# A change to a kernel

A Trainium2 kernel in Tile for eight cores. Each change is traced through the code before it is run; then its result is given, and at the end why.

## The inputs

From the reference program:

~~~python
D_MODEL = 2048
BATCH = 1
SEQ = 512
DEPTH = 1
HEAD_DIM = 128
HEADS_PER_GROUP = 4
ATTN_GROUPS = ((128, 1), (512, 4), (2048, 16))
N_ATTN_HEADS = HEADS_PER_GROUP * len(ATTN_GROUPS)
ATTN_OUT_WIDTH = HEADS_PER_GROUP * HEAD_DIM
HQ = N_ATTN_HEADS * HEAD_DIM
SSM_WIDTH = D_MODEL // 2
SSM_GROUP = 16
SSM_GROUPS = SSM_WIDTH // SSM_GROUP
SSM_STATE = 64
D_FF = -(-8 * D_MODEL // (3 * 256)) * 256
IN_SIZES = (HQ, HQ, HQ, SSM_WIDTH, D_MODEL, D_MODEL)
IN_WIDTH = sum(IN_SIZES)
IN_SPLITS = tuple(int(i) for i in np.cumsum(IN_SIZES)[:-1])
EPS = 1e-6
DT_MIN = 1e-3
DT_MAX = 1e-1
kernel_name = 'hybrid_dilated_attn_s5_gated'
_drawn_inputs = setup_float32
def setup_float32(seed: int = 0) -> dict:
    key = jax.random.key(0)
    ks = jax.random.split(key, 24)
    def nrm(k, shape, scale):
        return jax.random.normal(k, shape, jnp.float32) * scale
    def gain(k, n):
        return 1.0 + 0.02 * jax.random.normal(k, (DEPTH, n), jnp.float32)
    g, p, c = SSM_GROUPS, SSM_STATE, SSM_GROUP
    return {
        'x': nrm(ks[0], (BATCH, SEQ, D_MODEL), 1.0),
        'norm_mix_pre': gain(ks[1], D_MODEL),
        'w_in': nrm(ks[2], (DEPTH, D_MODEL, IN_WIDTH), D_MODEL ** -0.5),
        'w_attn_up': nrm(ks[3], (DEPTH, ATTN_OUT_WIDTH, D_MODEL), ATTN_OUT_WIDTH ** -0.5),
        'ssm_a_re': -0.5 + 0.01 * jax.random.normal(ks[4], (DEPTH, g, p), jnp.float32),
        'ssm_a_im': jnp.pi * jnp.arange(p, dtype=jnp.float32)[None, None, :] + 0.01 * jax.random.normal(ks[5], (DEPTH, g, p), jnp.float32),
        'ssm_log_dt': jax.random.uniform(ks[6], (DEPTH, g), jnp.float32, math.log(DT_MIN), math.log(DT_MAX)),
        'ssm_b_re': nrm(ks[7], (DEPTH, g, p, c), (2 * c) ** -0.5),
        'ssm_b_im': nrm(ks[8], (DEPTH, g, p, c), (2 * c) ** -0.5),
        'ssm_c_re': nrm(ks[9], (DEPTH, g, c, p), (2 * p) ** -0.5 * 4.0),
        'ssm_c_im': nrm(ks[10], (DEPTH, g, c, p), (2 * p) ** -0.5 * 4.0),
        'ssm_d': nrm(ks[11], (DEPTH, SSM_WIDTH), 1.0),
        'w_glu_v': nrm(ks[12], (DEPTH, SSM_WIDTH, D_MODEL), SSM_WIDTH ** -0.5),
        'w_glu_g': nrm(ks[13], (DEPTH, SSM_WIDTH, D_MODEL), SSM_WIDTH ** -0.5),
        'w_out': nrm(ks[14], (DEPTH, D_MODEL, D_MODEL), D_MODEL ** -0.5),
        'norm_mix_post': gain(ks[15], D_MODEL),
        'norm_ffn_pre': gain(ks[16], D_MODEL),
        'w_ffn_gate': nrm(ks[17], (DEPTH, D_MODEL, D_FF), D_MODEL ** -0.5),
        'w_ffn_up': nrm(ks[18], (DEPTH, D_MODEL, D_FF), D_MODEL ** -0.5),
        'w_ffn_down': nrm(ks[19], (DEPTH, D_FF, D_MODEL), D_FF ** -0.5),
        'norm_ffn_post': gain(ks[20], D_MODEL),
    }
def setup_float32(seed=0):
    import zlib
    import numpy as np
    out = dict(_drawn_inputs(seed))
    spreads = {}
    factors = {'ssm_a_re': 8.0, 'norm_mix_post': 3.352, 'norm_ffn_pre': 3.499, 'norm_ffn_post': 4.975}
    for name, (base, spread) in spreads.items():
        noise = np.random.default_rng([zlib.crc32(name.encode()), seed]).standard_normal(out[name].shape)
        drawn = base * np.exp(spread * noise) if base else spread * noise
        out[name] = __import__('jax').numpy.asarray(drawn.astype(out[name].dtype))
    for name, factor in factors.items():
        out[name] = (out[name] * factor).astype(out[name].dtype)
    return out
def setup_inputs():
    return {k: jnp.asarray(v).astype(jnp.bfloat16) for k, v in setup_float32(0).items()}
~~~

## The kernel

This version passes the check below. Parts that the changes do not touch are left out, as marked.

~~~python
import math
import concourse.bass as bass
from concourse import mybir
BF = mybir.dt.bfloat16
F32 = mybir.dt.float32
I32 = mybir.dt.int32
ALU = mybir.AluOpType
AF = mybir.ActivationFunctionType
AX = mybir.AxisListType
CORES = ("core_a", "core_b", "hbm")
GROUPS = [list(range(8))]
EPS = 1e-6
NEG = -1.0e30
ROUND = 12582912.0
def input_shard_spec():
    col = (None, None, CORES)
    return {
        "w_attn_up": col,
        "w_glu_v": col,
        "w_glu_g": col,
        "w_out": col,
        "w_ffn_gate": col,
# ... lines 23 to 33 left out
    }
def bc(ap, pos, n):
    shape = list(ap.shape)
    return ap.unsqueeze(pos).broadcast_to(shape[:pos] + [n] + shape[pos:])
def kernel(tc, ins, outs):
    nc = tc.nc
    V, A, G, T, S = nc.vector, nc.scalar, nc.gpsimd, nc.tensor, nc.sync
# ... lines 41 to 43 left out
    pid_g = G.partition_id()
    def rows(w):
        return w[0].rearrange("(k p) n -> p k n", p=128)
    def mm(o, l, r, st, sp):
        T.matmul(o, lhsT=l, rhs=r, start=st, stop=sp, skip_group_check=True)
    with (
        tc.sbuf_pool(name="const", bufs=1) as cp,
        tc.sbuf_pool(name="map", bufs=1) as mp,
        tc.psum_pool(name="acc", bufs=5) as accp,
        tc.psum_pool(name="aux", bufs=3) as auxp,
    ):
        def acc(name):
            return accp.tile([128, 512], F32, name=name, tag="acc")
        def aux(name, dtype=F32):
            return auxp.tile([128, 512 if dtype == F32 else 1024], dtype, name=name, tag="aux")
        ident = cp.tile([128, 128], BF, name="ident")
        identf = cp.tile([128, 128], F32, name="identf")
        onesf = cp.tile([128, 128], F32, name="onesf")
        onesb = cp.tile([128, 1], BF, name="onesb")
        nhalf = cp.tile([128, 4], F32, name="nhalf")
        V.memset(identf[:], 0.0)
        G.affine_select(out=identf[:], in_=identf[:], pattern=[[-1, 128]], compare_op=ALU.not_equal,
                        fill=1.0, base=0, channel_multiplier=1)
        V.tensor_copy(out=ident[:], in_=identf[:])
        V.memset(onesf[:], 1.0)
        V.memset(onesb[:], 1.0)
        V.memset(nhalf[:], -0.5)
        def at(shape, off, name, dtype=BF):
            return mp.tile(shape, dtype, name=name, offset=off)
        O_XG, O_X16, O_QK, O_W8, O_W4 = 16384, 32768, 57344, 81920, 90112
        O_WUP, O_GL, O_ATT, O_TA, O_C = 94208, 96256, 104448, 108544, 112640
        CH = 5632
# ... lines 76 to 78 left out
        x_own = at([128, 16, 256], O_X16 + 16384, "x_own")
        wk = [at([128, 16, 128], O_QK + o, "wk%d" % g) for g, o in enumerate((0, 8192, 12288))]
        wq = [at([128, 16, 128], O_QK + o, "wq%d" % g) for g, o in enumerate((4096, 16384, 20480))]
        wga = at([128, 16, 256], O_W8, "wga")
        wu_in = at([128, 16, 128], O_W4, "wu_in")
# ... lines 84 to 89 left out
        xown_f = cp.tile([128, 2, 512], BF, name="xown_f")
        xgo = cp.tile([128, 2, 512], BF, name="xgo")
        y_own = cp.tile([128, 512], BF, name="y_own")
        att_own = cp.tile([128, 256], BF, name="att_own")
        gna = cp.tile([16, 128], BF, name="gna")
        gns = cp.tile([34, 128], BF, name="gns")
        gT = cp.tile([128, 64], F32, name="gT")
        gg = cp.tile([128, 16], F32, name="gg")
        gfp = cp.tile([128, 256], BF, name="gfp")
        ssq = cp.tile([128, 4], F32, name="ssq")
        r_ct = cp.tile([128, 4], F32, name="r_ct")
        rb = cp.tile([128, 512], F32, name="rb")
        x2tok = cp.tile([128, 4, 256], BF, name="x2tok")
        with tc.sbuf_pool(name="ph1", bufs=1) as p1:
# ... lines 104 to 106 left out
            ar1 = p1.tile([8, 2, 64], BF, name="ar1")
            arow = p1.tile([8, 2, 2, 64], BF, name="arow")
            lrow = p1.tile([8, 1], BF, name="lrow")
            Bt = p1.tile([128, 2, 4, 16], BF, name="Bt")
            cr1 = p1.tile([128, 2, 64], BF, name="cr1")
            crow = p1.tile([128, 2, 2, 64], BF, name="crow")
            drow = p1.tile([128, 1], BF, name="drow")
            def load_x(i):
                S.dma_start(out=x_tok[:, :, i * 512:(i + 1) * 512], in_=xs[:, :, i * 512:(i + 1) * 512])
            def norm_rows(nm):
                return ins[nm][0].rearrange("(k p) -> k p", p=128)
            load_x(0)
# ... lines 119 to 133 left out
            S.dma_start(out=gns[32:34, :], in_=ins["norm_mix_post"][0, bass.ds(pid_s * 256, 256)].rearrange("(k p) -> k p", p=128))
            def head(t, base):
                return wv_in[:, :, bass.ds(base + h_s * 128, 128)]
            S.dma_start(out=wga[:], in_=wv_in[:, :, bass.ds(5632 + pid_s * 256, 256)])
# ... lines 138 to 152 left out
            Zb = p1.tile([128, 8, 2, 4, 32], BF, name="Zb")
            WC = p1.tile([128, 2, 9, 4, 32], BF, name="WC")
            KD = p1.tile([128, 8, 128], BF, name="KD")
# ... lines 156 to 161 left out
            cid = p1.tile([128, 2, 8], I32, name="cid")
            cidf = p1.tile([128, 2, 8], F32, name="cidf")
            hp = p1.tile([128, 2], F32, name="hp")
# ... lines 165 to 170 left out
            def f4(name, *shape):
                return p1.tile([128] + list(shape), F32, name=name)
            def w4(name, *shape, dtype=F32):
                return p1.tile([128] + list(shape), dtype, name=name, tag="t2k", bufs=6)
            lrowb = p1.tile([8, 128], BF, name="lrowb")
            V.tensor_copy(out=lrowb[:], in_=lrow[:].broadcast_to([8, 128]))
            V.tensor_copy(out=arow[:], in_=bc(ar1[:], 2, 2))
            V.tensor_copy(out=crow[:], in_=bc(cr1[:], 2, 2))
            pps = aux("pps", BF)
            for ri in range(2):
                T.transpose(pps[:, ri * 8:ri * 8 + 8], arow[:, ri].rearrange("g d p -> g (d p)"), ident[0:8, 0:8])
            T.transpose(pps[:, 16:24], lrowb[:], ident[0:8, 0:8])
            for ri in range(2):
                T.transpose(pps[:, 128 + ri * 128:256 + ri * 128], crow[:, ri].rearrange("g d p -> g (d p)"), ident[:])
            prm = f4("prm", 3, 4)
            Cs = f4("Cs", 2, 4, 16)
            pv3 = pps[:, 0:24].rearrange("p (t q s) -> p t q s", t=3, s=2)
            cv = pps[:, 128:384].rearrange("p (r q s c) -> p r q s c", r=2, q=4, s=2)
            for s in range(2):
                h0 = slice(s * 64, s * 64 + 64)
                V.tensor_copy(out=prm[h0], in_=pv3[h0, :, :, s])
                for ri in range(2):
                    V.tensor_copy(out=Cs[h0, ri], in_=cv[h0, ri, :, s, :])
            lre, lim = prm[:, 0, :], prm[:, 1, :]
            sqj = p1.tile([128, 512], BF, name="sqj")
            sst = p1.tile([128, 4, 4], F32, name="sst")
            for kb in range(4):
                for k2 in range(2):
                    k0 = kb * 4 + k2 * 2
                    tp = aux("tp", BF)
                    tpv = tp[:].rearrange("p (a b) -> p a b", a=2)
                    for kk in range(2):
                        for r in range(4):
                            ct = 2 * (r & 1) + (r >> 1)
                            T.transpose(tpv[:, kk, ct * 128:(ct + 1) * 128],
                                        x_tok[:, r, (k0 + kk) * 128:(k0 + kk + 1) * 128], ident[:])
                    if k2 == 1 and kb >= 1:
                        A.activation(out=xT[:, k0:k0 + 2, :], in_=tpv, func=AF.Copy)
                    else:
                        V.tensor_copy(out=xT[:, k0:k0 + 2, :], in_=tpv)
                    for kk in range(2):
                        (G if k2 == 0 and kk == 1 else V).tensor_scalar(out=xg[:, k0 + kk, :], in0=xT[:, k0 + kk, :],
                                        scalar1=gT[:, k0 + kk:k0 + kk + 1], scalar2=0.0,
                                                                        op0=ALU.mult, op1=ALU.add)
                G.tensor_copy(out=x_own[:, kb * 4:kb * 4 + 4, :],
                              in_=xg[:, kb * 4:kb * 4 + 4, bass.ds(par_g * 256, 256)])
                for r in range(4):
                    ct = 2 * (r & 1) + (r >> 1)
                    A.activation(out=sqj[:], in_=x_tok[:, r, kb * 512:(kb + 1) * 512], func=AF.Square,
                                 accum_out=sst[:, ct, kb:kb + 1])
            V.tensor_reduce(out=ssq[:], in_=sst[:], axis=AX.X, op=ALU.add)
            V.tensor_scalar(out=r_ct[:], in0=ssq[:], scalar1=1.0 / 2048, scalar2=EPS, op0=ALU.mult, op1=ALU.add)
            G.tensor_tensor(out=r_ct[:], in0=r_ct[:], in1=nhalf[:], op=ALU.pow)
            dg = p1.tile([128, 4, 128], F32, name="dg", tag="t2k", bufs=6)
# ... lines 225 to 229 left out
            rb_own = p1.tile([128, 256], F32, name="rb_own")
            r_own = p1.tile([128, 2], F32, name="r_own")
# ... lines 232 to 236 left out
            u_t = p1.tile([128, 512], BF, name="u_t")
# ... lines 238 to 240 left out
            def gate(w, dst, nm):
                for j in range(2):
                    gp = acc(nm)
                    for k in range(16):
                        mm(gp[:], w[:, k, j * 128:(j + 1) * 128], xg[:, k, :], k == 0, k == 15)
                    gtmp = p1.tile([128, 512], F32, name="gtmp", bufs=2)
                    V.tensor_tensor(out=gtmp[:], in0=gp[:], in1=rb[:], op=ALU.mult)
                    A.activation(out=dst[:, j, :], in_=gtmp[:], func=AF.Tanh, scale=0.5)
# ... lines 249 to 253 left out
            sl = p1.tile([128, 3], F32, name="sl")
# ... lines 255 to 260 left out
            pmask = p1.tile([128, 4], F32, name="pmask")
            G.memset(pmask[:], 0.0)
            for q in range(4):
                G.memset(pmask[q * 32:(q + 1) * 32, q:q + 1], 1.0)
            d0i = w4("d0i", 512, dtype=I32)
            d1i = p1.tile([128, 128], I32, name="d1i")
            d0 = w4("d0", 512)
            d1 = f4("d1", 128)
            G.iota(d0i[:], pattern=[[-1, 2], [-2, 2], [-4, 128]], base=0, channel_multiplier=4)
            G.iota(d1i[:], pattern=[[-4, 128]], base=0, channel_multiplier=4)
            V.tensor_copy(out=d0[:], in_=d0i[:])
            V.tensor_copy(out=d1[:], in_=d1i[:])
            bias = f4("bias", 2, 768)
            e0, e1 = w4("e0", 512), w4("e1", 512)
            for t in range(2):
                V.tensor_scalar(out=e0[:], in0=d0[:], scalar1=hp[:, 1:2], scalar2=2.0 * t, op0=ALU.add, op1=ALU.add)
                V.scalar_tensor_tensor(out=e1[:], in0=e0[:], scalar=-128.0, in1=e0[:], op0=ALU.add, op1=ALU.mult)
                V.tensor_scalar(out=e1[:], in0=e1[:], scalar1=0.5, scalar2=NEG, op0=ALU.is_gt, op1=ALU.mult)
                V.scalar_tensor_tensor(out=bias[:, t, 0:512], in0=e0[:], scalar=sl[:, 0:1], in1=e1[:], op0=ALU.mult, op1=ALU.add)
            m1, m2 = f4("m1", 128), f4("m2", 128)
            d1m = p1.tile([128, 128], I32, name="d1m")
            V.tensor_scalar(out=m1[:], in0=d1[:], scalar1=-0.5, scalar2=NEG, op0=ALU.is_lt, op1=ALU.mult)
# ... lines 283 to 285 left out
            V.tensor_tensor(out=m2[:], in0=m2[:], in1=m1[:], op=ALU.add)
            V.scalar_tensor_tensor(out=bias[:, 0, 640:768], in0=d1[:], scalar=sl[:, 2:3], in1=m2[:], op0=ALU.mult, op1=ALU.add)
            G.tensor_copy(out=bias[:, 1, 512:768], in_=bias[:, 0, 512:768])
            V.tensor_copy(out=xown_f[:], in_=xT[:, bass.ds(pid_v * 2, 2), :])
            for j in range(2):
                V.tensor_scalar(out=xgo[:, j, :], in0=xown_f[:, j, :], scalar1=gT[:, 48 + j:49 + j], scalar2=None, op0=ALU.mult)
            dt = f4("dt", 4)
            A.activation(out=dt[:], in_=prm[:, 2, :], func=AF.Exp)
            ar, ai = f4("ar", 4), f4("ai", 4)
            V.tensor_tensor(out=ar[:], in0=lre, in1=dt[:], op=ALU.mult)
            V.scalar_tensor_tensor(out=ai[:], in0=lim, scalar=1.0 / (2 * math.pi), in1=dt[:], op0=ALU.mult, op1=ALU.mult)
            kki = p1.tile([128, 4, 9], I32, name="kki")
            kkf = f4("kkf", 4, 9)
            nni = p1.tile([128, 4, 64], I32, name="nni")
            nnf = f4("nnf", 4, 64)
            G.iota(kki[:], pattern=[[0, 4], [1, 9]], base=0, channel_multiplier=0)
            G.iota(nni[:], pattern=[[0, 4], [1, 64]], base=0, channel_multiplier=0)
            V.tensor_copy(out=kkf[:], in_=kki[:])
            V.tensor_copy(out=nnf[:], in_=nni[:])
            mag = f4("mag", 4, 9)
            V.tensor_tensor(out=mag[:], in0=kkf[:], in1=bc(ar[:], 2, 9), op=ALU.mult)
            A.activation(out=mag[:], in_=mag[:], func=AF.Exp)
            fr = w4("fr", 2, 4, 73)
            tmp = w4("tmp", 2, 4, 73)
            V.tensor_tensor(out=fr[:, 0, :, 0:9], in0=kkf[:], in1=bc(ai[:], 2, 9), op=ALU.mult)
            a8 = f4("a8", 4)
            a8r = f4("a8r", 4)
            V.tensor_scalar(out=a8[:], in0=ai[:], scalar1=8.0, scalar2=None, op0=ALU.mult)
            V.tensor_scalar(out=a8r[:], in0=a8[:], scalar1=ROUND, scalar2=ROUND, op0=ALU.add, op1=ALU.subtract)
            V.tensor_tensor(out=a8[:], in0=a8[:], in1=a8r[:], op=ALU.subtract)
            V.tensor_tensor(out=fr[:, 0, :, 9:73], in0=nnf[:], in1=bc(a8[:], 2, 64), op=ALU.mult)
            V.tensor_scalar(out=tmp[:, 0], in0=fr[:, 0], scalar1=ROUND, scalar2=ROUND, op0=ALU.add, op1=ALU.subtract)
            V.tensor_tensor(out=fr[:, 0], in0=fr[:, 0], in1=tmp[:, 0], op=ALU.subtract)
            V.tensor_scalar(out=fr[:, 1], in0=fr[:, 0], scalar1=0.25, scalar2=None, op0=ALU.add)
            V.tensor_scalar(out=tmp[:, 1], in0=fr[:, 1], scalar1=ROUND, scalar2=ROUND, op0=ALU.add, op1=ALU.subtract)
            V.tensor_tensor(out=fr[:, 1], in0=fr[:, 1], in1=tmp[:, 1], op=ALU.subtract)
            sc = f4("sc", 2, 4, 73)
            A.activation(out=sc[:], in_=fr[:], func=AF.Sin, scale=2 * math.pi * (1 - 1e-7))
            Lre, Lim = f4("Lre", 4, 9), f4("Lim", 4, 9)
            V.tensor_tensor(out=Lre[:], in0=mag[:], in1=sc[:, 1, :, 0:9], op=ALU.mult)
            V.tensor_tensor(out=Lim[:], in0=mag[:], in1=sc[:, 0, :, 0:9], op=ALU.mult)
            ssn, csn = sc[:, 0, :, 9:73], sc[:, 1, :, 9:73]
            cc2 = f4("cc2", 2, 4, 64)
            rho = f4("rho", 2, 4, 64)
            ssneg = f4("ssneg", 4, 64)
            for ri in range(2):
                G.tensor_copy(out=cc2[:, ri], in_=csn)
                V.tensor_copy(out=rho[:, ri], in_=bc(mag[:, :, 8], 2, 64))
            V.memset(rho[:, :, :, 0:1], 0.0)
            V.tensor_scalar(out=ssneg[:], in0=ssn, scalar1=-1.0, scalar2=None, op0=ALU.mult)
            w1, w2, w3, den = f4("w1", 4), f4("w2", 4), f4("w3", 4), f4("den", 4)
            wre, wim = f4("wre", 4), f4("wim", 4)
            V.tensor_tensor(out=w1[:], in0=lre, in1=lre, op=ALU.mult)
            V.tensor_tensor(out=w2[:], in0=lim, in1=lim, op=ALU.mult)
            V.tensor_tensor(out=den[:], in0=w1[:], in1=w2[:], op=ALU.add)
            V.reciprocal(den[:], den[:])
            V.tensor_scalar(out=w3[:], in0=Lre[:, :, 1], scalar1=-1.0, scalar2=None, op0=ALU.add)
            V.tensor_tensor(out=w1[:], in0=w3[:], in1=lre, op=ALU.mult)
            V.tensor_tensor(out=w2[:], in0=Lim[:, :, 1], in1=lim, op=ALU.mult)
            V.tensor_tensor(out=w1[:], in0=w1[:], in1=w2[:], op=ALU.add)
            V.tensor_tensor(out=wre[:], in0=w1[:], in1=den[:], op=ALU.mult)
            V.tensor_tensor(out=w1[:], in0=Lim[:, :, 1], in1=lre, op=ALU.mult)
            V.tensor_tensor(out=w2[:], in0=w3[:], in1=lim, op=ALU.mult)
            V.tensor_tensor(out=w1[:], in0=w1[:], in1=w2[:], op=ALU.subtract)
            V.tensor_tensor(out=wim[:], in0=w1[:], in1=den[:], op=ALU.mult)
            Bb = f4("Bb", 2, 4, 16)
            b1, b2 = f4("b1", 4, 16), f4("b2", 4, 16)
            V.tensor_tensor(out=b1[:], in0=Bt[:, 0], in1=bc(wre[:], 2, 16), op=ALU.mult)
            V.tensor_tensor(out=b2[:], in0=Bt[:, 1], in1=bc(wim[:], 2, 16), op=ALU.mult)
            V.tensor_tensor(out=Bb[:, 0], in0=b1[:], in1=b2[:], op=ALU.subtract)
            V.tensor_tensor(out=b1[:], in0=Bt[:, 1], in1=bc(wre[:], 2, 16), op=ALU.mult)
            V.tensor_tensor(out=b2[:], in0=Bt[:, 0], in1=bc(wim[:], 2, 16), op=ALU.mult)
# ... lines 358 to 374 left out
            WBT = p1.tile([128, 8, 2, 128], BF, name="WBT")
# ... lines 376 to 393 left out
            QT = p1.tile([128, 3, 256], BF, name="QT")
            KT0 = p1.tile([128, 512], BF, name="KT0")
            KT12 = p1.tile([128, 2, 256], BF, name="KT12")
            V0 = p1.tile([128, 4, 128], BF, name="V0")
            V12 = p1.tile([128, 2, 256], BF, name="V12")
# ... lines 399 to 401 left out
            V.tensor_tensor(out=KT0[:], in0=ps[:], in1=rb[:], op=ALU.mult)
            def own(w, dst, nm):
                p = acc(nm)
                for k in range(16):
                    mm(p[:, 0:256], w[:, k, :], x_own[:, k, :], k == 0, k == 15)
                V.tensor_tensor(out=dst, in0=p[:, 0:256], in1=rb_own[:], op=ALU.mult)
# ... lines 408 to 413 left out
            with tc.collective(replica_groups=GROUPS, shared_outs=[y_all[:], att_all[:]], sems=2) as cc:
# ... lines 415 to 431 left out
                Sx = p1.tile([128, 2, 4, 65], BF, name="Sx")
# ... lines 433 to 454 left out
                for t in range(2):
# ... lines 456 to 463 left out
                    mx = p1.tile([128, 1], F32, name="mx", bufs=2)
                    V.tensor_reduce(out=mx[:], in_=s_[:], axis=AX.X, op=ALU.max, negate=True)
                    P_ = p1.tile([128, 768], BF, name="P_", bufs=2)
                    sm = p1.tile([128, 1], F32, name="sm", bufs=2)
# ... lines 468 to 473 left out
                    PT = p1.tile([128, 768], BF, name="PT", bufs=2)
                    A.activation(out=PT[:], in_=pt[:, 0:768], func=AF.Copy)
                    for j in range(6):
                        vl = V0[:, j, :] if j < 4 else V12[:, t, (j - 4) * 128:(j - 3) * 128]
                        mm(ops_[:, tt], vl, PT[:, j * 128:(j + 1) * 128], j == 0, j == 5)
                V.tensor_copy(out=att_own[:], in_=ops_[:, 0:256])
                inc = cc.remote_dma_broadcast_einops(att_all[:], att_own[:], remote_sem=cc.sems[1], repeat="R p f -> S p R f")
                cc.wait_inc(cc.sems[1], inc, acquire=[att_all[:]])
                yps = aux("yps")
                yv = yps[:].rearrange("p (n i) -> p n i", i=8)
                uv = u_t[:].rearrange("p (n i) -> p n i", i=8)
                for k in range(8):
                    mm(yv[:, :, k:8], KD[:, k, :], uv[:, :, 0:8 - k], k == 0, False)
                for q in range(4):
                    for ri in range(2):
                        for i in range(8):
                            mm(yv[q * 32:(q + 1) * 32, :, i], WC[:, ri, i + 1, q, :], Sx[:, ri, q, 0:64], False, ri == 1)
                A.activation(out=y_own[:].rearrange("c (p b i) -> c p b i", p=2, b=2),
                             in_=yps[:].rearrange("c (i b p) -> c p b i", b=2, p=2), func=AF.Gelu_apprx_tanh)
                inc = cc.remote_dma_broadcast_einops(y_all[:], y_own[:], remote_sem=cc.sems[0], repeat="R p f -> S p R f")
                cc.wait_inc(cc.sems[0], inc, acquire=[y_all[:]])
                gate(wgs, ts_, "gsp")
                for k in range(16):
                    G.tensor_scalar(out=xT[:, k, :], in0=xT[:, k, :], scalar1=gT[:, 32 + k:33 + k], scalar2=0.0, op0=ALU.mult, op1=ALU.add)
        with tc.sbuf_pool(name="ph2", bufs=1, reuse_waits="tile") as p2:
            wout = at([128, 16, 256], O_QK, "wout")
            wdh = at([128, 4, 256], O_X16 + 4 * CH, "wdh")
            wh = at([128, 16, 2, 64], O_W4, "wh")
            dn = ins["w_ffn_down"][0].rearrange("(r f) n -> r f n", r=8)
            chunks = []
            for i, off in enumerate((O_C, O_C + CH, O_X16, O_X16 + CH, O_X16 + 2 * CH, O_X16 + 3 * CH, O_QK + 16384, O_XG)):
                chunks.append(at([128, 4, 704], off, "wc%d" % i))
            def wgt(k):
                return chunks[2 * (k // 4)][:, k % 4]
            def wut(k):
                return chunks[2 * (k // 4) + 1][:, k % 4]
            def load_chunk(i, dep=None):
                t = chunks[i]
                if dep is not None:
                    V.tensor_copy(out=t[0:1, 0, 0:1], in_=dep)
                w = rows(ins["w_ffn_gate" if i % 2 == 0 else "w_ffn_up"])
                S.dma_start(out=t[:], in_=w[:, 4 * (i // 2):4 * (i // 2) + 4, :])
            load_chunk(0)
            V.tensor_copy(out=wout[0:1, 0, 0:1], in_=y_own[0:1, 0:1])
            S.dma_start(out=wout[:], in_=rows(ins["w_out"]))
            load_chunk(1, y_own[0:1, 0:1])
            load_chunk(2, y_own[0:1, 0:1])
            mg_all = [p2.tile([128, 8, 2, 256], BF, name="mg_all%d" % h, tag="hB%d" % h) for h in range(2)]
            m_all = [p2.tile([128, 8, 2, 256], BF, name="m_all%d" % h, tag="m%d" % h) for h in range(2)]
            st_all = [p2.tile([128, 8, 6], F32, name="st_all%d" % h) for h in range(2)]
            fs_all = [p2.tile([128, 8, 1], F32, name="fs_all%d" % h) for h in range(4)]
            orow = out[0].rearrange("(i r) d -> r i d", r=4)
            def bcast(cc, i, dst, src, pat):
                inc = cc.remote_dma_broadcast_einops(dst, src, remote_sem=cc.sems[i], repeat=pat)
                cc.wait_inc(cc.sems[i], inc, acquire=[dst])
            def rsqrt(dst, src, n, mul):
                V.tensor_scalar(out=dst, in0=src, scalar1=mul, scalar2=EPS, op0=ALU.mult, op1=ALU.add)
                G.tensor_tensor(out=dst, in0=dst, in1=nhalf[:, 0:n], op=ALU.pow)
# ... lines 532 to 535 left out
            def stage_glu(h):
                hs = slice(h * 256, (h + 1) * 256)
                pgt, pv = acc("pgt"), acc("pv")
                for p, w in ((pgt, wgg), (pv, wgv)):
                    for j in range(2):
                        for k in range(8):
                            mm(p[:, j * 256:(j + 1) * 256], w[:, k, j * 128:(j + 1) * 128], y_all[:, k, hs], k == 0, k == 7)
                tg = p2.tile([128, 512], BF, name="tg", bufs=2)
                A.activation(out=tg[:], in_=pgt[:], func=AF.Tanh, scale=0.5)
                s1 = p2.tile([128, 2, 256], F32, name="s1") if h else at([128, 2, 256], O_QK + 16384 + CH, "s1_0", F32)
# ... lines 546 to 548 left out
            def stage_c(cc, h):
                hs = slice(h * 256, (h + 1) * 256)
                mg = p2.tile([128, 2, 256], BF, name="mg", bufs=2)
# ... lines 552 to 561 left out
            def stage_d(cc, h):
# ... lines 563 to 568 left out
                mo = p2.tile([128, 2, 256], BF, name="mo", bufs=2)
# ... lines 570 to 577 left out
                for t in range(2):
                    for q in range(3):
                        for j in range(2):
                            mm(sp[:, t * 3 + q:t * 3 + q + 1], sq3[:, q, j, t * 128:(t + 1) * 128], onesb[:], j == 0, j == 1)
                st = p2.tile([128, 6], F32, name="st", bufs=2)
                V.tensor_copy(out=st[:], in_=sp[:, 0:6])
# ... lines 584 to 586 left out
            def stage_e(h):
                hs = slice(h * 256, (h + 1) * 256)
                tot = p2.tile([128, 2, 3], F32, name="tot", bufs=2)
                V.tensor_reduce(out=tot[:].rearrange("p a b -> p (a b)"), in_=st_all[h][:].rearrange("p r f -> p f r"), axis=AX.X, op=ALU.add)
                rr = p2.tile([128, 2, 2], F32, name="rr", bufs=2)
                rsqrt(rr[:, 0, :], tot[:, :, 0], 2, 0.25 / 2048)
                V.tensor_scalar(out=rr[:, 0, :], in0=rr[:, 0, :], scalar1=0.5, scalar2=None, op0=ALU.mult)
                def spread(src, nm):
                    d = p2.tile([128, 2, 128], F32, name="d" + nm, tag="dsp", bufs=2)
                    for t in range(2):
                        V.tensor_scalar(out=d[:, t, :], in0=identf[:], scalar1=src[:, t:t + 1], scalar2=None, op0=ALU.mult)
                    p = aux("p" + nm)
                    mm(p[:, 0:256], onesf[:], d[:].rearrange("p a b -> p (a b)"), True, True)
                    o = p2.tile([128, 256], F32, name="o" + nm, bufs=2)
                    A.activation(out=o[:], in_=p[:, 0:256], func=AF.Copy)
                    return o
                rb1 = spread(rr[:, 0, :], "r1")
                h2 = at([128, 16, 256], (O_XG + 8192, O_W8)[h], "h2_%d" % h)
                for k in range(16):
                    if h == 0 and k % 4 == 0:
                        for a in range(2):
                            V.tensor_copy(out=wh[:, k:k + 4, a, :], in_=chunks[k // 2 + a][:, :, 640:704])
                    tk = p2.tile([128, 256], BF, name="tk", bufs=4)
                    V.scalar_tensor_tensor(out=tk[:], in0=m_all[h][:, k // 2, k % 2, :], scalar=gg[:, k:k + 1], in1=rb1[:], op0=ALU.mult, op1=ALU.mult)
                    V.tensor_tensor(out=h2[:, k, :], in0=tk[:], in1=xT[:, k, hs], op=ALU.add)
                e1_ = p2.tile([128, 2], F32, name="e1_", bufs=2)
                V.scalar_tensor_tensor(out=e1_[:], in0=rr[:, 0, :], scalar=1.0, in1=tot[:, :, 2], op0=ALU.mult, op1=ALU.mult)
                V.scalar_tensor_tensor(out=e1_[:], in0=tot[:, :, 1], scalar=2.0, in1=e1_[:], op0=ALU.mult, op1=ALU.add)
                V.tensor_tensor(out=e1_[:], in0=e1_[:], in1=rr[:, 0, :], op=ALU.mult)
                V.tensor_tensor(out=e1_[:], in0=e1_[:], in1=ssq[:, 2 * h:2 * h + 2], op=ALU.add)
                rsqrt(rr[:, 1, :], e1_[:], 2, 1.0 / 2048)
                rb2[h] = spread(rr[:, 1, :], "r2")
                x2o = p2.tile([128, 2, 256], BF, name="x2o", bufs=1)
                for j in range(2):
                    t3 = p2.tile([128, 256], F32, name="t3", tag="w1k", bufs=3)
                    V.scalar_tensor_tensor(out=t3[:], in0=m_own[h][:, j, :], scalar=gT[:, 48 + j:49 + j], in1=rb1[:], op0=ALU.mult, op1=ALU.mult)
                    V.tensor_tensor(out=x2o[:, j, :], in0=t3[:], in1=xown_f[:, j, hs], op=ALU.add)
                tp = aux("x2p", BF)
                for t in range(2):
                    for j in range(2):
                        T.transpose(tp[:, t * 256 + j * 128:t * 256 + (j + 1) * 128], x2o[:, j, t * 128:(t + 1) * 128], ident[:])
                A.activation(out=x2tok[:, 2 * h:2 * h + 2, :].rearrange("p a b -> p (a b)"), in_=tp[:, 0:512], func=AF.Copy)
                return h2
            def ffn(cc, h, h2, base):
                r2b = rb2[h]
                hidH = p2.tile([64, 256], BF, name="hidH", bufs=2)
                hidA = p2.tile([128, 2, 256], BF, name="hidA", bufs=2)
                hidB = p2.tile([128, 3, 256], BF, name="hidB", bufs=2)
                def act(tu, up, dst, n):
                    th = p2.tile([128, 256], BF, name="th", bufs=3)
                    A.activation(out=th[0:n], in_=tu, func=AF.Tanh, scale=0.5)
                    hv = p2.tile([128, 256], BF, name="hv", bufs=3)
                    V.scalar_tensor_tensor(out=hv[0:n], in0=th[0:n], scalar=1.0, in1=tu, op0=ALU.add, op1=ALU.mult)
                    V.tensor_tensor(out=dst, in0=hv[0:n], in1=up, op=ALU.mult)
                def pair_out(ps, dst):
                    tu = p2.tile([128, 2, 256], BF, name="tu", bufs=3)
                    V.tensor_tensor(out=tu[:], in0=ps[:].rearrange("p (a f) -> p a f", a=2), in1=bc(r2b[:], 1, 2), op=ALU.mult)
                    act(tu[:, 0], tu[:, 1], dst, 128)
                p0, p1_, ph = acc("fp"), acc("fp"), acc("fp")
                for k in range(16):
                    mm(ph[:, 0:256], wh[:, k].rearrange("p a b -> p (a b)"), h2[:, k, :], k == 0, k == 15)
                    for i, p in ((0, p0), (1, p1_)):
                        for a, w in ((0, wgt), (1, wut)):
                            mm(p[:, a * 256:(a + 1) * 256], w(k)[:, i * 128:(i + 1) * 128], h2[:, k, :], k == 0 and a == 0, k == 15)
                tg = p2.tile([64, 256], BF, name="tgh", bufs=2)
                tu_ = p2.tile([64, 256], BF, name="tuh", bufs=2)
                V.tensor_tensor(out=tg[:], in0=ph[0:64, 0:256], in1=r2b[0:64], op=ALU.mult)
                V.tensor_tensor(out=tu_[:], in0=ph[64:128, 0:256], in1=r2b[64:128], op=ALU.mult)
                act(tg[:], tu_[:], hidH[:], 64)
                bcast(cc, base, hH[:, h], hidH[:], "R p f -> S p R f")
                for s in range(2):
                    S.dma_start(out=hh[h][s * 64:(s + 1) * 64], in_=hH[:, h, s::2, :])
                pair_out(p0, hidA[:, 0])
                pair_out(p1_, hidA[:, 1])
                bcast(cc, base + 1, hA[h][:], hidA[:], "R p i f -> S p R i f")
                for i in range(2, 5):
                    p = acc("fp")
                    for a, w in ((0, wgt), (1, wut)):
                        for k in range(16):
                            mm(p[:, a * 256:(a + 1) * 256], w(k)[:, i * 128:(i + 1) * 128], h2[:, k, :], k == 0, k == 15)
                    pair_out(p, hidB[:, i - 2])
                bcast(cc, base + 2, hB[h][:], hidB[:], "R p i f -> S p R i f")
            wds = []
            def wdr(r):
                return wds[0][0][:, r] if r < 6 else wds[0][1][:, r - 6]
            def down(cc, h, t, base):
                ct = 2 * h + t
                tt = slice(t * 128, (t + 1) * 128)
                p = acc("dp")
                n = 0
                for r in range(8):
                    for i in range(2):
                        mm(p[:, 0:256], hA[h][:, r, i, tt], wdr(r)[:, i, :], n == 0, False)
                        n += 1
                for j in range(4):
                    mm(p[:, 0:256], hh[h][:, j, tt], wdh[:, j, :], False, False)
                for r in range(8):
                    for i in range(3):
                        mm(p[:, 0:256], hB[h][:, r, i, tt], wdr(r)[:, 2 + i, :], False, r == 7 and i == 2)
                fs = p2.tile([128, 1], F32, name="fs", bufs=2)
                fj = p2.tile([128, 256], BF, name="fj", bufs=1)
                A.activation(out=fj[:], in_=p[:, 0:256], func=AF.Square, accum_out=fs[:])
                bcast(cc, base, fs_all[ct][:], fs[:], "R p f -> S p R f")
                r3 = p2.tile([128, 1], F32, name="r3", bufs=2)
# ... lines 691 to 693 left out
                f1 = p2.tile([128, 256], F32, name="f1", tag="w1k", bufs=3)
                V.scalar_tensor_tensor(out=f1[:], in0=p[:, 0:256], scalar=r3[:, 0:1], in1=gfp[:], op0=ALU.mult, op1=ALU.mult)
                fo = p2.tile([128, 256], BF, name="fo", bufs=2)
                V.tensor_tensor(out=fo[:], in0=f1[:], in1=x2tok[:, ct, :], op=ALU.add)
                return fo
            def emit(cc, ct, sem, fo):
                dst = fo_all[ct][:]
                bcast(cc, sem, dst, fo[:], "R p f -> S p R f")
                r4 = 2 * (ct & 1) + (ct >> 1)
                S.dma_start(out=orow[r4], in_=dst.rearrange("p r f -> p (r f)"))
            with tc.collective(replica_groups=GROUPS, sems=6,
                               shared_outs=[t[:] for t in mg_all + m_all + st_all]) as cc:
                stage_glu(0)
                stage_c(cc, 0)
# ... lines 708 to 721 left out
            hA.append(p2.tile([128, 8, 2, 256], BF, name="hA1", tag="hB1"))
            hB = [p2.tile([128, 8, 3, 256], BF, name="hB0", tag="hB0"), at([128, 8, 3, 256], O_WUP, "hB1")]
            hH = p2.tile([64, 2, 8, 256], BF, name="hH", tag="m0")
            hh = [at([128, 4, 256], O_TA + 2048 * h, "hh%d" % h) for h in range(2)]
            wdB = at([128, 2, 5, 256], O_QK, "wdB")
            def load_down(r, t):
                S.dma_start(out=t, in_=dn[r, 0:640].rearrange("(i p) n -> p i n", p=128))
            with tc.collective(replica_groups=GROUPS, sems=6,
                               shared_outs=[t[:] for t in [hH] + hA + hB]) as cc:
                ffn(cc, 0, h2a, 0)
                h2b = stage_e(1)
                for r in (6, 7):
                    load_down(r, wdB[:, r - 6])
                wdA = at([128, 6, 5, 256], 0, "wdA")
                for r in range(6):
                    load_down(r, wdA[:, r])
                wds.append((wdA, wdB))
                ffn(cc, 1, h2b, 3)
            fo_all = [at([128, 8, 256], O_X16 + i * 4096, "fo_all%d" % i) for i in range(4)]
            with tc.collective(replica_groups=GROUPS, sems=8,
                               shared_outs=[t[:] for t in fs_all + fo_all]) as cc:
                for ct in range(4):
                    emit(cc, ct, 4 + ct, down(cc, ct // 2, ct % 2, ct))
~~~

## The check

Each version is built for the chip and then run in the instruction-level simulator with its race detector on. The run must end, and the outputs must be finite and agree with the reference within bounds. A version can fail by a data race, a semaphore race, a deadlock, NaN or inf, wrong values, a read of memory that it has not written, or a refusal by the build. The simulator fills memory that was never written with NaN and refuses most reads of bytes that still belong to an earlier tile. Tile gives a tile its slot at its first write; tiles of one tag take their slots in the order in which the code first writes them, while other ready work may be reordered; a deadlock over slots is found when the kernel is built.

## Change 1, to the kernel above

~~~diff
--- before.py
+++ after.py
@@ -49,8 +49,8 @@
     with (
         tc.sbuf_pool(name="const", bufs=1) as cp,
         tc.sbuf_pool(name="map", bufs=1) as mp,
-        tc.psum_pool(name="acc", bufs=5) as accp,
-        tc.psum_pool(name="aux", bufs=3) as auxp,
+        tc.psum_pool(name="acc", bufs=4) as accp,
+        tc.psum_pool(name="aux", bufs=4) as auxp,
     ):
         def acc(name):
             return accp.tile([128, 512], F32, name=name, tag="acc")
@@ -192,6 +192,42 @@
                 for ri in range(2):
                     V.tensor_copy(out=Cs[h0, ri], in_=cv[h0, ri, :, s, :])
             lre, lim = prm[:, 0, :], prm[:, 1, :]
+            dt = f4("dt", 4)
+            A.activation(out=dt[:], in_=prm[:, 2, :], func=AF.Exp)
+            ar, ai = f4("ar", 4), f4("ai", 4)
+            V.tensor_tensor(out=ar[:], in0=lre, in1=dt[:], op=ALU.mult)
+            V.scalar_tensor_tensor(out=ai[:], in0=lim, scalar=1.0 / (2 * math.pi), in1=dt[:], op0=ALU.mult, op1=ALU.mult)
+            kki = p1.tile([128, 4, 9], I32, name="kki")
+            kkf = f4("kkf", 4, 9)
+            nni = p1.tile([128, 4, 64], I32, name="nni")
+            nnf = f4("nnf", 4, 64)
+            G.iota(kki[:], pattern=[[0, 4], [1, 9]], base=0, channel_multiplier=0)
+            G.iota(nni[:], pattern=[[0, 4], [1, 64]], base=0, channel_multiplier=0)
+            V.tensor_copy(out=kkf[:], in_=kki[:])
+            V.tensor_copy(out=nnf[:], in_=nni[:])
+            mag = f4("mag", 4, 9)
+            V.tensor_tensor(out=mag[:], in0=kkf[:], in1=bc(ar[:], 2, 9), op=ALU.mult)
+            A.activation(out=mag[:], in_=mag[:], func=AF.Exp)
+            fr = w4("fr", 2, 4, 73)
+            tmp = w4("tmp", 2, 4, 73)
+            V.tensor_tensor(out=fr[:, 0, :, 0:9], in0=kkf[:], in1=bc(ai[:], 2, 9), op=ALU.mult)
+            a8 = f4("a8", 4)
+            a8r = f4("a8r", 4)
+            V.tensor_scalar(out=a8[:], in0=ai[:], scalar1=8.0, scalar2=None, op0=ALU.mult)
+            V.tensor_scalar(out=a8r[:], in0=a8[:], scalar1=ROUND, scalar2=ROUND, op0=ALU.add, op1=ALU.subtract)
+            V.tensor_tensor(out=a8[:], in0=a8[:], in1=a8r[:], op=ALU.subtract)
+            V.tensor_tensor(out=fr[:, 0, :, 9:73], in0=nnf[:], in1=bc(a8[:], 2, 64), op=ALU.mult)
+            V.tensor_scalar(out=tmp[:, 0], in0=fr[:, 0], scalar1=ROUND, scalar2=ROUND, op0=ALU.add, op1=ALU.subtract)
+            V.tensor_tensor(out=fr[:, 0], in0=fr[:, 0], in1=tmp[:, 0], op=ALU.subtract)
+            V.tensor_scalar(out=fr[:, 1], in0=fr[:, 0], scalar1=0.25, scalar2=None, op0=ALU.add)
+            V.tensor_scalar(out=tmp[:, 1], in0=fr[:, 1], scalar1=ROUND, scalar2=ROUND, op0=ALU.add, op1=ALU.subtract)
+            V.tensor_tensor(out=fr[:, 1], in0=fr[:, 1], in1=tmp[:, 1], op=ALU.subtract)
+            sc = f4("sc", 2, 4, 73)
+            A.activation(out=sc[:], in_=fr[:], func=AF.Sin, scale=2 * math.pi * (1 - 1e-7))
+            Lre, Lim = f4("Lre", 4, 9), f4("Lim", 4, 9)
+            V.tensor_tensor(out=Lre[:], in0=mag[:], in1=sc[:, 1, :, 0:9], op=ALU.mult)
+            V.tensor_tensor(out=Lim[:], in0=mag[:], in1=sc[:, 0, :, 0:9], op=ALU.mult)
+            ssn, csn = sc[:, 0, :, 9:73], sc[:, 1, :, 9:73]
             sqj = p1.tile([128, 512], BF, name="sqj")
             sst = p1.tile([128, 4, 4], F32, name="sst")
             for kb in range(4):
@@ -289,42 +325,6 @@
             V.tensor_copy(out=xown_f[:], in_=xT[:, bass.ds(pid_v * 2, 2), :])
             for j in range(2):
                 V.tensor_scalar(out=xgo[:, j, :], in0=xown_f[:, j, :], scalar1=gT[:, 48 + j:49 + j], scalar2=None, op0=ALU.mult)
-            dt = f4("dt", 4)
-            A.activation(out=dt[:], in_=prm[:, 2, :], func=AF.Exp)
-            ar, ai = f4("ar", 4), f4("ai", 4)
-            V.tensor_tensor(out=ar[:], in0=lre, in1=dt[:], op=ALU.mult)
-            V.scalar_tensor_tensor(out=ai[:], in0=lim, scalar=1.0 / (2 * math.pi), in1=dt[:], op0=ALU.mult, op1=ALU.mult)
-            kki = p1.tile([128, 4, 9], I32, name="kki")
-            kkf = f4("kkf", 4, 9)
-            nni = p1.tile([128, 4, 64], I32, name="nni")
-            nnf = f4("nnf", 4, 64)
-            G.iota(kki[:], pattern=[[0, 4], [1, 9]], base=0, channel_multiplier=0)
-            G.iota(nni[:], pattern=[[0, 4], [1, 64]], base=0, channel_multiplier=0)
-            V.tensor_copy(out=kkf[:], in_=kki[:])
-            V.tensor_copy(out=nnf[:], in_=nni[:])
-            mag = f4("mag", 4, 9)
-            V.tensor_tensor(out=mag[:], in0=kkf[:], in1=bc(ar[:], 2, 9), op=ALU.mult)
-            A.activation(out=mag[:], in_=mag[:], func=AF.Exp)
-            fr = w4("fr", 2, 4, 73)
-            tmp = w4("tmp", 2, 4, 73)
-            V.tensor_tensor(out=fr[:, 0, :, 0:9], in0=kkf[:], in1=bc(ai[:], 2, 9), op=ALU.mult)
-            a8 = f4("a8", 4)
-            a8r = f4("a8r", 4)
-            V.tensor_scalar(out=a8[:], in0=ai[:], scalar1=8.0, scalar2=None, op0=ALU.mult)
-            V.tensor_scalar(out=a8r[:], in0=a8[:], scalar1=ROUND, scalar2=ROUND, op0=ALU.add, op1=ALU.subtract)
-            V.tensor_tensor(out=a8[:], in0=a8[:], in1=a8r[:], op=ALU.subtract)
-            V.tensor_tensor(out=fr[:, 0, :, 9:73], in0=nnf[:], in1=bc(a8[:], 2, 64), op=ALU.mult)
-            V.tensor_scalar(out=tmp[:, 0], in0=fr[:, 0], scalar1=ROUND, scalar2=ROUND, op0=ALU.add, op1=ALU.subtract)
-            V.tensor_tensor(out=fr[:, 0], in0=fr[:, 0], in1=tmp[:, 0], op=ALU.subtract)
-            V.tensor_scalar(out=fr[:, 1], in0=fr[:, 0], scalar1=0.25, scalar2=None, op0=ALU.add)
-            V.tensor_scalar(out=tmp[:, 1], in0=fr[:, 1], scalar1=ROUND, scalar2=ROUND, op0=ALU.add, op1=ALU.subtract)
-            V.tensor_tensor(out=fr[:, 1], in0=fr[:, 1], in1=tmp[:, 1], op=ALU.subtract)
-            sc = f4("sc", 2, 4, 73)
-            A.activation(out=sc[:], in_=fr[:], func=AF.Sin, scale=2 * math.pi * (1 - 1e-7))
-            Lre, Lim = f4("Lre", 4, 9), f4("Lim", 4, 9)
-            V.tensor_tensor(out=Lre[:], in0=mag[:], in1=sc[:, 1, :, 0:9], op=ALU.mult)
-            V.tensor_tensor(out=Lim[:], in0=mag[:], in1=sc[:, 0, :, 0:9], op=ALU.mult)
-            ssn, csn = sc[:, 0, :, 9:73], sc[:, 1, :, 9:73]
             cc2 = f4("cc2", 2, 4, 64)
             rho = f4("rho", 2, 4, 64)
             ssneg = f4("ssneg", 4, 64)
@@ -498,21 +498,23 @@
         with tc.sbuf_pool(name="ph2", bufs=1, reuse_waits="tile") as p2:
             wout = at([128, 16, 256], O_QK, "wout")
             wdh = at([128, 4, 256], O_X16 + 4 * CH, "wdh")
-            wh = at([128, 16, 2, 64], O_W4, "wh")
             dn = ins["w_ffn_down"][0].rearrange("(r f) n -> r f n", r=8)
             chunks = []
             for i, off in enumerate((O_C, O_C + CH, O_X16, O_X16 + CH, O_X16 + 2 * CH, O_X16 + 3 * CH, O_QK + 16384, O_XG)):
-                chunks.append(at([128, 4, 704], off, "wc%d" % i))
+                chunks.append(at([128, 2, 2, 704], off, "wc%d" % i))
             def wgt(k):
-                return chunks[2 * (k // 4)][:, k % 4]
+                return chunks[k // 2][:, k % 2, 0]
             def wut(k):
-                return chunks[2 * (k // 4) + 1][:, k % 4]
+                return chunks[k // 2][:, k % 2, 1]
+            def wht(k):
+                return chunks[k // 2][:, k % 2, :, 640:704]
             def load_chunk(i, dep=None):
                 t = chunks[i]
                 if dep is not None:
-                    V.tensor_copy(out=t[0:1, 0, 0:1], in_=dep)
-                w = rows(ins["w_ffn_gate" if i % 2 == 0 else "w_ffn_up"])
-                S.dma_start(out=t[:], in_=w[:, 4 * (i // 2):4 * (i // 2) + 4, :])
+                    V.tensor_copy(out=t[0:1, 0, 0, 0:1], in_=dep)
+                    V.tensor_copy(out=t[0:1, 0, 1, 0:1], in_=dep)
+                for a, nm in enumerate(("w_ffn_gate", "w_ffn_up")):
+                    S.dma_start(out=t[:, :, a, :], in_=rows(ins[nm])[:, 2 * i:2 * i + 2, :])
             load_chunk(0)
             V.tensor_copy(out=wout[0:1, 0, 0:1], in_=y_own[0:1, 0:1])
             S.dma_start(out=wout[:], in_=rows(ins["w_out"]))
@@ -603,9 +605,6 @@
                 rb1 = spread(rr[:, 0, :], "r1")
                 h2 = at([128, 16, 256], (O_XG + 8192, O_W8)[h], "h2_%d" % h)
                 for k in range(16):
-                    if h == 0 and k % 4 == 0:
-                        for a in range(2):
-                            V.tensor_copy(out=wh[:, k:k + 4, a, :], in_=chunks[k // 2 + a][:, :, 640:704])
                     tk = p2.tile([128, 256], BF, name="tk", bufs=4)
                     V.scalar_tensor_tensor(out=tk[:], in0=m_all[h][:, k // 2, k % 2, :], scalar=gg[:, k:k + 1], in1=rb1[:], op0=ALU.mult, op1=ALU.mult)
                     V.tensor_tensor(out=h2[:, k, :], in0=tk[:], in1=xT[:, k, hs], op=ALU.add)
@@ -644,7 +643,7 @@
                     act(tu[:, 0], tu[:, 1], dst, 128)
                 p0, p1_, ph = acc("fp"), acc("fp"), acc("fp")
                 for k in range(16):
-                    mm(ph[:, 0:256], wh[:, k].rearrange("p a b -> p (a b)"), h2[:, k, :], k == 0, k == 15)
+                    mm(ph[:, 0:256], wht(k), h2[:, k, :], k == 0, k == 15)
                     for i, p in ((0, p0), (1, p1_)):
                         for a, w in ((0, wgt), (1, wut)):
                             mm(p[:, a * 256:(a + 1) * 256], w(k)[:, i * 128:(i + 1) * 128], h2[:, k, :], k == 0 and a == 0, k == 15)
@@ -654,6 +653,11 @@
                 V.tensor_tensor(out=tu_[:], in0=ph[64:128, 0:256], in1=r2b[64:128], op=ALU.mult)
                 act(tg[:], tu_[:], hidH[:], 64)
                 bcast(cc, base, hH[:, h], hidH[:], "R p f -> S p R f")
+                if h == 0:
+                    for i in range(2):
+                        V.tensor_copy(out=wdB[0:1, i, 0, 0:1], in_=hidH[0:1, 0:1])
+                    for r in (6, 7):
+                        load_down(r, wdB[:, r - 6])
                 for s in range(2):
                     S.dma_start(out=hh[h][s * 64:(s + 1) * 64], in_=hH[:, h, s::2, :])
                 pair_out(p0, hidA[:, 0])
@@ -730,8 +734,6 @@
                                shared_outs=[t[:] for t in [hH] + hA + hB]) as cc:
                 ffn(cc, 0, h2a, 0)
                 h2b = stage_e(1)
-                for r in (6, 7):
-                    load_down(r, wdB[:, r - 6])
                 wdA = at([128, 6, 5, 256], 0, "wdA")
                 for r in range(6):
                     load_down(r, wdA[:, r])
~~~

### Trace

1. The diff in order:
 - Pools: `acc` goes from 5 to 4 banks, `aux` from 3 to 4.
 - The block from `dt` to `ssn, csn` moves ahead of the `kb` loop; it uses `f4` tiles and tag `t2k` (`fr`, `tmp`).
 - `wh` disappears. Chunks become `[128, 2, 2, 704]`, `wht` is new, and `load_chunk` issues two DMAs and two marker copies.
 - The `wh` copies leave `stage_e`.
 - `ph` takes `wht(k)` as its stationary operand.
 - The `load_down` calls for r = 6, 7 move into `ffn` at h = 0, with marker copies into `wdB`.

2. PSUM total. 4 + 4 = 8 banks of 2 KiB. An `aux` tile is 512 fp32 or 1024 bf16, which is one bank either way. The total stays 8.

3. Can four `acc` slots starve? In `ffn`, `ph`, `p0`, `p1_` are first written at k = 0, in that order: three slots. The loop for i = 2 takes the fourth. i = 3 takes the slot of `ph`, whose last readers are the two products into `tg` and `tu_`, both earlier in the code; i = 4 takes that of `p0`, read by `pair_out(p0, ...)`. `stage_glu` holds two in the printed part. `own` and `gate` hold one at a time, and `down` holds one until `f1`. A cycle needs a fifth live tile before any of the four has had its last access, and no printed line makes one. The attention score lines and the bodies of `stage_c` and `stage_d` are partly left out, so their peak cannot be counted. `aux` only gains a slot.

4. The moved block: are its inputs written? `dt` reads `prm[:, 2, :]`, copied from `pv3` before `lre, lim`. `ar` and `ai` read `lre`, `lim`, `dt`. `kki` and `nni` come from iota. `fr[:, 0]` columns 0:9 and 9:73 are both written before the `tmp[:, 0]` line, and `fr[:, 1]` before `sc`. `f4` and `w4` are defined above `pps`. The printed lines the block jumped over rebind none of `dt, ar, ai, mag, sc, Lre, Lim, ssn, csn`: they bind `tp`, `dg`, `d0`, `e0`, `m1`, `bias` and loop indices. The values are unchanged, since the block uses nothing produced in the lines skipped.

5. Tag `t2k`, six buffers. The old printed order was `dg, d0i, d0, e0, e1, fr, tmp`; the new one is `fr, tmp, dg, d0i, d0, e0, e1`. The largest is 2·4·73·4 = 2336 bytes in both. The seventh, `e1`, needs a slot that one of the six has freed: `fr`'s last reader is the `Sin` activation, far earlier in code order, and `tmp`'s is earlier still. That activation depends on nothing after `prm`, so it does not wait on `e1`. Program order satisfies every slot wait.

6. ScalarE in the new place. `Exp`, `Exp`, `Sin` now come before the `Square` and `Copy` calls. The Trainium skill's ScalarE page says a missing table set gives garbage, but that the compiler puts a load before each activation needing one. The `Sin` argument stays within about ±π because `fr` has its rounded part removed. Only time changes.

7. Chunk geometry. 4·704 and 2·2·704 are both 2816 elements, 5632 bytes = `CH`, so every offset holds. Chunk i gets rows 2i and 2i+1 of both weights. k = 0 uses chunk 0 row 0; k = 7 uses chunk 3 row 1; k = 15 uses chunk 7 row 1. `w[:, 2 * i:2 * i + 2, :]` at i = 7 ends at 16. The destination `t[:, :, a, :]` is [128, 2, 704], equal to the source, with later dims stepping inside a partition.

8. Do both DMAs of a chunk stay behind the dependency marker? The markers hit `t[0:1, 0, 0, 0:1]` and `t[0:1, 0, 1, 0:1]`, one inside each DMA's destination, so each DMA has a write-after-write edge on one. For chunks 1 and 2 the operands are [1, 1] bf16 from `y_own`. `load_chunk(0)` has no marker, as before. Calls for 3 to 7 are in left-out lines; however, the old `stage_e(0)` read all eight chunks, so those calls precede that stage, and `ffn` comes after it.

9. `wht(k)` as stationary operand. `chunks[k // 2][:, k % 2, :, 640:704]` is [128, 2, 64], steps 704 and 1, 128 columns in all. Does it match the output's 128 partitions? Yes: gate at 0–63, up at 64–127, which is how `ph[0:64]` and `ph[64:128]` are read. The old copy into `wh[:, k, a, :]` produced the same order. The SBUF page describes operands as a partition dim plus step/count pairs in up to four dims, so two free dims are encodable; 2-byte alignment holds (640·2 and 704·2 are even). Whether the builder demands a single free dim is not shown.

10. Lifetimes after losing `wh`. Chunks now are read by `ph` in both `ffn` calls, but `p0`, `p1_` and the i loop already read them in both. `fo_all` (32768 to 49152) covers chunks 2 to 4, which reach 49664, and comes in the last collective. `wdA` (0 to 15360) touches no chunk: the lowest is at 16384. 90112 to 94208 is now used by nothing after `wu_in` in the printed lines; `h2_1` ends at 81920 + 8192 = 90112.

11. `wdB` earlier. It covers 57344 to 62464, inside `wout` (57344 to 65536). Could the load hit `wout` while `stage_d(1)` reads it? The `stage_d` call lines are left out, yet `m_all` is a shared output of the first collective in `ph2`, and `st_all`, `m_all` halves must be sent there, before `ffn(cc, 0, ...)`. The overlapping map tile makes the first write of `wdB` wait for `wout`'s readers. That first write is now the marker copy from `hidH[0:1, 0:1]`, after `act(..., hidH[:], 64)` has written it. Each DMA covers its marker: `wdB[:, 0]` and `wdB[:, 1]`.

12. Names and queue order there. `wdB` and `load_down` are bound before the call of `ffn`, so the closure resolves. `if h == 0` runs them once; h = 1 skips them. `wds.append` still precedes `down`, so `wdr(6)` reads `wds[0][1][:, 0]`, loaded. On the Sync queue the two loads sit before the `hh` copies. Can that stop a peer? They wait on the marker, which needs `hidH`, which the broadcast needs also and which depends on no remote arrival inside this `bcast`. No loop forms.

13. Weighing. Every printed access has a writer, an order and a matching shape. The riskiest new access is the marker and load into `wdB` over `wout`'s bytes, closed by the marker's read of `hidH` and the map tiles' overlap wait, with `stage_d` bound to the earlier collective by `m_all`. What remains open is the peak of `acc` in unprinted lines (a deadlock at build if it exceeded four) and acceptance of the two-dim stationary operand. The forecast is a pass.

Verdict before the run: it passes the check (chance of passing: 82 in 100).

### Result

The version was refused by the build.

~~~text
AssertionError: matmul: the stationary operand (lhsT) lowers to [[2816, 128], [704, 2], [1, 64]], which must be a [K, M] pattern with exactly one free dimension (got 3 dims including the partition dim); slice or rearrange lhsT so its free dims merge (the compiler back end: "RHS AP can only have one free dimension")
~~~

## Trying a fix

The message gives the stationary operand as [[2816, 128], [704, 2], [1, 64]]. That is `wht(k)`: a chunk row of 2·2·704 = 2816 elements per partition, two blocks 704 apart, and columns 640:704 of each. The two blocks merge into 128 columns only if the step is 64, so the `lhsT` has two free dims where one is allowed. The old `wh` copy made the step 64; the change of `ph`'s operand to `wht(k)` set the fault off. Step 9 left this rule open. A repair has to put the gate tail and the up tail side by side without a copy. Loading each row as gate 0:704, up 640:704, up 0:640 does so, and keeps one product per k. The other printed stationary slices of the chunks have one free dim.

~~~diff
--- before.py
+++ after.py
@@ -502,18 +502,18 @@
             chunks = []
             for i, off in enumerate((O_C, O_C + CH, O_X16, O_X16 + CH, O_X16 + 2 * CH, O_X16 + 3 * CH, O_QK + 16384, O_XG)):
-                chunks.append(at([128, 2, 2, 704], off, "wc%d" % i))
+                chunks.append(at([128, 2, 1408], off, "wc%d" % i))
             def wgt(k):
-                return chunks[k // 2][:, k % 2, 0]
+                return chunks[k // 2][:, k % 2, 0:704]
             def wut(k):
-                return chunks[k // 2][:, k % 2, 1]
+                return chunks[k // 2][:, k % 2, 768:1408]
             def wht(k):
-                return chunks[k // 2][:, k % 2, :, 640:704]
+                return chunks[k // 2][:, k % 2, 640:768]
             def load_chunk(i, dep=None):
                 t = chunks[i]
                 if dep is not None:
-                    V.tensor_copy(out=t[0:1, 0, 0, 0:1], in_=dep)
-                    V.tensor_copy(out=t[0:1, 0, 1, 0:1], in_=dep)
-                for a, nm in enumerate(("w_ffn_gate", "w_ffn_up")):
-                    S.dma_start(out=t[:, :, a, :], in_=rows(ins[nm])[:, 2 * i:2 * i + 2, :])
+                    for c in (0, 704, 768):
+                        V.tensor_copy(out=t[0:1, 0, c:c + 1], in_=dep)
+                for nm, c, s, n in (("w_ffn_gate", 0, 0, 704), ("w_ffn_up", 704, 640, 64), ("w_ffn_up", 768, 0, 640)):
+                    S.dma_start(out=t[:, :, c:c + n], in_=rows(ins[nm])[:, 2 * i:2 * i + 2, s:s + n])
             load_chunk(0)
             V.tensor_copy(out=wout[0:1, 0, 0:1], in_=y_own[0:1, 0:1])
~~~

Columns 640:768 are contiguous, so `wht(k)` lowers to [[2816, 128], [1, 128]], gate tail first. The three DMAs write 704 + 64 + 640 = 1408 columns once each, and each covers its own marker. `wut(k)` is read only up to column 640, which it has. A chunk stays 5632 bytes. The new cost is a third DMA per chunk. The refusal may have hidden a slot deadlock in `acc`, whose peak rests partly on left-out lines; a pass is likelier. Chance of passing: 80 in 100.

The patched version passed the check.

The run confirms that a chunk row with the two tails side by side builds and gives right values; it was not run on a chip. The patch cures the fault and keeps the change, at one more DMA and, where `dep` is given, one more marker per chunk. No run tested its hunks alone. "A repair has to put the gate tail and the up tail side by side" is false: one product per tail, into `ph[0:64, 0:256]` and `ph[64:128, 0:256]`, would also give each operand one free dim.

## Why change 1 failed

The build's message sets the rule that decides the case: without `perf_mode=DoubleRow`, a stationary operand has one free dimension besides the partitions, so a sliced view qualifies only where its free dims merge.

Before the change the dense tile `wh` protected the line. `V.tensor_copy` gathered both tails into it, and `wh[:, k].rearrange("p a b -> p (a b)")` was one run per partition. A patched chunk row holds such a run itself.

On a chip. The build refuses this version, so no program exists and nothing reaches a chip.

The trace in hindsight. Step 9 went wrong. It wrote out the pattern, "steps 704 and 1, 128 columns in all", and then passed it because the SBUF page allows step/count pairs in up to four dims. That page describes operand patterns in general; the message sets a narrower rule for `lhsT`, so the two do not conflict. The step left the builder's demand as "not shown", and step 13 carried it as a remainder while forecasting a pass. The `rearrange` in the removed product line was the clue.

Step 11 takes `stage_d` to be the reader of `wout`, though its printed lines show no such read. The patched version keeps the early `wdB` load and the four `acc` slots and passed the check, though which stage reads `wout` is still not printed. Step 7's geometry and step 10's byte ranges recount correctly.

To carry over. When a change drops a staging copy and feeds a sliced view straight to a matmul as `lhsT`, write out its steps and counts and check that the free dims merge into one; matching the column count and order is not enough.
